# A change to a kernel

A Trainium2 kernel in Tile for eight cores. Each change is traced through the code before it is run; then its result is given, and at the end why.

## The inputs

From the reference program:

~~~python
D_MODEL = 2048
BATCH = 1
SEQ = 256
DEPTH = 2
N_MIXERS = 2
NORM_EPS = 1e-6
ATT_HEADS = 16
ATT_HEAD_DIM = D_MODEL // ATT_HEADS
ATT_WIDTH = ATT_HEADS * ATT_HEAD_DIM
MOBA_BLOCK = 256
MOBA_TOPK = 3
MOBA_QCHUNK = 16
ROPE_THETA = 10000.0
MLSTM_HEADS = 8
MLSTM_V_WIDTH = 2 * D_MODEL
MLSTM_V_DIM = MLSTM_V_WIDTH // MLSTM_HEADS
MLSTM_QK_DIM = MLSTM_V_DIM // 2
MLSTM_QK_WIDTH = MLSTM_HEADS * MLSTM_QK_DIM
MLSTM_CONV = 4
MLSTM_CHUNK = 64
MLSTM_IN_WIDTH = 2 * MLSTM_QK_WIDTH + 3 * MLSTM_V_WIDTH + 2 * MLSTM_HEADS
kernel_name = "hybrid_moba_mlstm_adaln"
_drawn_inputs = setup_float32
def setup_float32(seed: int = 0) -> dict:
    key = jax.random.key(0)
    ks = jax.random.split(key, 16)
    d = D_MODEL
    n_att = (DEPTH + 1) // 2
    n_ml = DEPTH // 2
    nrm = jax.random.normal
    x = nrm(ks[0], (BATCH, SEQ, d), jnp.float32)
    c = nrm(ks[1], (BATCH, d), jnp.float32)
    norm_w = 1.0 + 0.02 * nrm(ks[2], (DEPTH, d), jnp.float32)
    ada_w = nrm(ks[3], (DEPTH, d, 3 * d), jnp.float32) * d ** -0.5
    ada_b = 0.02 * nrm(ks[4], (DEPTH, 3 * d), jnp.float32)
    att_w_in = nrm(ks[5], (n_att, d, 4 * ATT_WIDTH), jnp.float32) * d ** -0.5
    att_q_norm = 1.0 + 0.02 * nrm(ks[6], (n_att, ATT_HEAD_DIM), jnp.float32)
    att_k_norm = 1.0 + 0.02 * nrm(ks[7], (n_att, ATT_HEAD_DIM), jnp.float32)
    att_w_out = nrm(ks[8], (n_att, ATT_WIDTH, d), jnp.float32) * ATT_WIDTH ** -0.5
    mlstm_w_in = nrm(ks[9], (n_ml, d, MLSTM_IN_WIDTH), jnp.float32) * d ** -0.5
    i_bias = 0.1 * nrm(ks[10], (n_ml, MLSTM_HEADS), jnp.float32)
    f_bias = 3.0 + 3.0 * jax.random.uniform(ks[11], (n_ml, MLSTM_HEADS), jnp.float32)
    mlstm_gate_b = jnp.concatenate([i_bias, f_bias], axis=-1)
    mlstm_conv_w = nrm(ks[12], (n_ml, MLSTM_CONV, 2 * MLSTM_QK_WIDTH), jnp.float32) * MLSTM_CONV ** -0.5
    mlstm_norm_w = 1.0 + 0.02 * nrm(ks[13], (n_ml, MLSTM_V_WIDTH), jnp.float32)
    mlstm_w_out = nrm(ks[14], (n_ml, MLSTM_V_WIDTH, d), jnp.float32) * MLSTM_V_WIDTH ** -0.5
    return {"x": x, "c": c, "norm_w": norm_w, "ada_w": ada_w, "ada_b": ada_b,
            "att_w_in": att_w_in, "att_q_norm": att_q_norm, "att_k_norm": att_k_norm,
            "att_w_out": att_w_out, "mlstm_w_in": mlstm_w_in, "mlstm_gate_b": mlstm_gate_b,
            "mlstm_conv_w": mlstm_conv_w, "mlstm_norm_w": mlstm_norm_w, "mlstm_w_out": mlstm_w_out}
def setup_float32(seed=0):
    import zlib
    import numpy as np
    out = dict(_drawn_inputs(seed))
    spreads = {}
    factors = {'norm_w': 6.063, 'att_q_norm': 8.0, 'att_k_norm': 8.0, 'mlstm_norm_w': 8.0}
    for name, (base, spread) in spreads.items():
        noise = np.random.default_rng([zlib.crc32(name.encode()), seed]).standard_normal(out[name].shape)
        drawn = base * np.exp(spread * noise) if base else spread * noise
        out[name] = __import__('jax').numpy.asarray(drawn.astype(out[name].dtype))
    for name, factor in factors.items():
        out[name] = (out[name] * factor).astype(out[name].dtype)
    return out
def setup_inputs():
    return {k: jnp.asarray(v).astype(jnp.bfloat16) for k, v in setup_float32(0).items()}
~~~

## The kernel

This version passes the check below.

~~~python
import numpy as np
import concourse.bass as bass
import concourse.masks as masks
from concourse import mybir
G8 = [list(range(8))]
BF, FP, F32 = mybir.dt.bfloat16, mybir.dt.float16, mybir.dt.float32
AF = mybir.ActivationFunctionType
OP = mybir.AluOpType
AX = mybir.AxisListType
EPS = 1e-6
SYNC = mybir.DependencyInfo(mybir.DependencyClass.Sync, mybir.DependencyReason.DATA)
def input_shard_spec():
    ax = ("core_a", "core_b", "hbm")
    return {"att_w_out": (None, None, ax), "mlstm_w_out": (None, None, ax)}
def _rope_tables():
    half = 64
    inv = 10000.0 ** (-np.arange(half, dtype=np.float32) / half)
    ang = np.arange(256, dtype=np.float32)[:, None] * inv[None, :].astype(np.float32)
    cos, sin = np.cos(ang), np.sin(ang)
    t = np.concatenate([cos, sin], -1).astype(np.float32)
    return np.ascontiguousarray(t.reshape(2, 128, 128).transpose(1, 0, 2))
def kernel(tc, ins, outs):
    nc = tc.nc
    V, S, T, P = nc.vector, nc.scalar, nc.tensor, nc.gpsimd
    pid = nc.sync.partition_id()
    out = outs[0]
    pools = []
    def pool(**k):
        p = (tc.psum_pool if k.pop("ps", False) else tc.sbuf_pool)(**k)
        pools.append(p)
        return p.__enter__()
    cp = pool(name="cp", bufs=1)
    wp = pool(name="wp", bufs=1)
    ap_ = pool(name="ap", bufs=1)
    tp = pool(name="tp", bufs=2)
    psA = pool(name="psA", bufs=4, ps=True)
    psB = pool(name="psB", bufs=4, ps=True)
    def acc():
        return psA.tile([128, 512], F32, name="acc", tag="acc")
    def pm(shape, dt=F32):
        return psB.tile(shape, dt, name="pm", tag="pm")
    identb = cp.tile([128, 128], BF, name="identb")
    masks.make_identity(nc, identb[:])
    identh = cp.tile([128, 128], FP, name="identh")
    masks.make_identity(nc, identh[:])
    ident = cp.tile([128, 128], F32, name="ident")
    masks.make_identity(nc, ident[:])
    maskb = cp.tile([128, 128], BF, name="maskb")
    masks.make_causal_mask(nc, maskb[:], -1e30)
    triU = cp.tile([128, 128], F32, name="triU")
    masks.make_upper_triangular(nc, triU[:], 1.0, True)
    ones = cp.tile([128, 128], F32, name="ones")
    V.memset(ones[:], 1.0)
    onesm = cp.tile([8, 128], F32, name="onesm")
    V.memset(onesm[:], 1.0 / 2048.0)
    onesb = cp.tile([128, 2], BF, name="onesb")
    V.memset(onesb[:], 1.0)
    onesr = cp.tile([1, 128], BF, name="onesr")
    V.memset(onesr[:], 1.0)
    zb = cp.tile([128, 512], BF, name="zb")
    V.memset(zb[:], 0.0)
    e10 = cp.tile([1, 2], BF, name="e10")
    V.memset(e10[:], 0.0)
    V.memset(e10[:, 0:1], 1.0)
    epst = cp.tile([128, 1], F32, name="epst")
    V.memset(epst[:], EPS)
    onet = cp.tile([128, 1], F32, name="onet")
    V.memset(onet[:], 1.0)
    S.preload_act_table_set("natural_log_exp_and_others")
    DEPTH = 4
    loads = []
    def load(o, i, depth=DEPTH):
        ld = nc.sync.dma_start(out=o, in_=i)
        if len(loads) >= depth:
            tc.add_manual_dep(ld.ins, loads[-depth].ins.name, SYNC, reason="pace")
        loads.append(ld)
    def small(o, i):
        nc.sync.dma_start(out=o, in_=i)
    xv = ins["x"][0].rearrange("(h p) c -> p h c", p=128)
    xt = ap_.tile([128, 2, 2048], BF, name="xt", tag="x8a")
    S.dma_start(out=xt[:, 0], in_=xv[:, 0])
    sm = cp.tile([48, 128], BF, name="sm")
    S.dma_start(out=sm[0:16], in_=ins["c"].rearrange("o (k p) -> (o k) p", p=128))
    S.dma_start(out=sm[16:48], in_=ins["norm_w"].rearrange("l (k p) -> (l k) p", p=128))
    adab = cp.tile([1, 2, 3, 256], BF, name="adab")
    qkr = cp.tile([1, 2, 128], BF, name="qkr")
    cw = cp.tile([8, 256], BF, name="cw")
    pidP = nc.gpsimd.partition_id()
    for g in range(2):
        P.dma_start(out=cw[4 * g : 4 * g + 4], in_=ins["mlstm_conv_w"][0][:, bass.ds(pidP * 256 + 2048 * g, 256)])
    P.dma_start(out=qkr[:, 0], in_=ins["att_q_norm"][:])
    P.dma_start(out=qkr[:, 1], in_=ins["att_k_norm"][:])
    ada = [ins["ada_w"][l].rearrange("(kt p) (g c) -> p kt g c", p=128, g=3) for l in range(2)]
    ass = [None, None]
    adg = [None, None]
    rope = tp.tile([128, 2, 128], F32, name="rope", bufs=1)
    early = [
        (rope[:], nc.inline_tensor(_rope_tables(), name="rope_tab")[:]),
        (adab[:], ins["ada_b"].rearrange("l (g c) -> l g c", g=3)[:, :, bass.ds(pid * 256, 256)].unsqueeze(0)),
    ]
    def load_ass(l):
        ass[l] = wp.tile([128, 16, 2, 256], BF, name="ass", tag="ass")
        for k in range(0, 16, 4):
            for g in range(2):
                load(ass[l][:, k : k + 4, g], ada[l][:, k : k + 4, g, bass.ds(pid * 256, 256)])
                if early and (k, g) > (0, 0):
                    small(*early.pop(0))
    def load_adg(l):
        adg[l] = wp.tile([128, 16, 256], BF, name="adg", tag="adg")
        for k in range(0, 16, 4):
            load(adg[l][:, k : k + 4], ada[l][:, k : k + 4, 2, bass.ds(pid * 256, 256)], 3)
    load_ass(0)
    load(xt[:, 1], xv[:, 1])
    w1a = wp.tile([128, 16, 2, 256], BF, name="w1a", tag="w1a")
    w1b = wp.tile([128, 16, 2, 256], BF, name="w1b", tag="w1b")
    w1v = ins["att_w_in"][0].rearrange("(kt p) (g c) -> p kt g c", p=128, g=4)
    nwr = cp.tile([1, 512], BF, name="nwr")
    gbr = cp.tile([128, 16], BF, name="gbr")
    oh = cp.tile([128, 8], F32, name="oh")
    xs = ap_.tile([128, 2, 256], BF, name="xs")
    smalls = [
        (oh[:], nc.inline_tensor(np.eye(8, dtype=np.float32).reshape(64), name="eye8")[bass.ds(pid * 8, 8)].partition_broadcast(128)),
        (gbr[:], ins["mlstm_gate_b"][0].partition_broadcast(128)),
        (nwr[:], ins["mlstm_norm_w"][:, bass.ds(pid * 512, 512)]),
    ]
    pieces = [(w1a, k, g, g) for k in range(0, 16, 4) for g in range(2)]
    pieces += [(w1b, k, g, 2 + g) for g in (1, 0) for k in range(0, 16, 4)]
    for n, (w, k, g, c) in enumerate(pieces):
        load(w[:, k : k + 4, g], w1v[:, k : k + 4, c, bass.ds(pid * 256, 256)], 3 if n < 4 else DEPTH)
        if smalls and n > 4:
            small(*smalls.pop(0))
    wo1 = wp.tile([128, 16, 256], BF, name="wo1")
    wo1v = ins["att_w_out"][0].rearrange("(kt p) c -> p kt c", p=128)
    for k in range(0, 16, 4):
        load(wo1[:, k : k + 4], wo1v[:, k : k + 4], 3)
    load_adg(0)
    small(xs[:], ins["x"][0].rearrange("(h p) c -> p h c", p=128)[:, :, bass.ds(pid * 256, 256)])
    load_ass(1)
    w2v = ins["mlstm_w_in"][0].rearrange("(kt p) c -> p kt c", p=128)
    wg = wp.tile([128, 16, 16], BF, name="wg")
    w2qk = wp.tile([128, 16, 512], BF, name="w2qk")
    w2v_ = wp.tile([128, 16, 512], BF, name="w2v")
    w2o = wp.tile([128, 16, 512], BF, name="w2o", tag="ass")
    w2z = wp.tile([128, 16, 512], BF, name="w2z", tag="w1a")
    def load_tok(n, w):
        for k in range(16):
            load(w[:, k : k + 1], w2v[:, k : k + 1, bass.ds(pid * 512 + 4096 * (n + 1), 512)], (1, 2, 3, 4)[k] if n == 0 and k < 4 else 6)
    load_tok(0, w2v_)
    load(wg[:], w2v[:, :, 16384:16400])
    for s in range(2):
        for k in range(0, 16, 2):
            load(w2qk[:, k : k + 2, s * 256 : s * 256 + 256], w2v[:, k : k + 2, bass.ds(pid * 256 + s * 2048, 256)], 6)
    load_tok(1, w2o)
    load_tok(2, w2z)
    load_adg(1)
    wo2 = wp.tile([128, 32, 256], BF, name="wo2", tag="w1b")
    wo2v = ins["mlstm_w_out"][0].rearrange("(kt p) c -> p kt c", p=128)
    for k in range(0, 32, 4):
        load(wo2[:, k : k + 4], wo2v[:, k : k + 4])
    def rsqrt(o, i, n, tmp):
        S.activation(tmp, i, AF.Ln, bias=epst[0 : i.shape[0]], scale=1.0 / n)
        return S.activation(o, tmp, AF.Exp, scale=-0.5)
    def gather(*groups):
        outs_ = [d for g in groups for d, _, _ in g]
        with tc.collective(replica_groups=G8, shared_outs=outs_, sems=len(groups)) as cc:
            ns = []
            for g, recv in zip(groups, cc.sems):
                n = 0
                for d, s, pat in g:
                    n += cc.remote_dma_broadcast_einops(d, s, remote_sem=recv, repeat=pat)
                ns.append(n)
            for g, recv, n in zip(groups, cc.sems, ns):
                cc.wait_inc(recv, n, acquire=[d for d, _, _ in g])
    cT = cp.tile([128, 48], F32, name="cT")
    ce = cp.tile([128, 16], F32, name="ce")
    ch = cp.tile([128, 16, 2], BF, name="ch")
    def c_prep():
        pt = pm([128, 48], BF)
        T.transpose(pt[:], sm[:], identb[0:48, 0:48])
        V.tensor_copy(cT[:], pt[:])
        S.activation(ce[:], cT[:, 0:16], AF.Exp, scale=-1.0)
        V.tensor_scalar_add(ce[:], ce[:], 1.0)
        V.reciprocal(ce[:], ce[:])
        V.tensor_mul(ce[:], ce[:], cT[:, 0:16])
        V.tensor_copy(ch[:, :, 0], ce[:])
        V.tensor_sub(ch[:, :, 1], ce[:], ch[:, :, 0])
    def ada_begin(nj, bias):
        ps = pm([128, nj, 2])
        T.matmul(ps[:], lhsT=zb[:, 0:128], rhs=zb[:, 0 : 2 * nj], start=True, stop=False, skip_group_check=True)
        for j in range(nj):
            T.matmul(ps[:, j], lhsT=bias(j), rhs=e10[:], start=False, stop=False, skip_group_check=True)
        return ps
    def ada_part(ps, w, nj, k0, k1):
        for kt in range(k0, k1):
            for j in range(nj):
                T.matmul(ps[:, j], lhsT=w(kt, j), rhs=ch[:, kt], start=False, stop=(kt == 15), skip_group_check=True)
    def ada_end(ps, nj):
        o = tp.tile([128, nj], F32, name="adac", tag="adac%d" % nj, bufs=2)
        V.tensor_reduce(o[:], ps[:], AX.X, OP.add)
        return o
    def ss_w(l):
        return lambda kt, j: ass[l][:, kt, j // 2, (j % 2) * 128 : (j % 2) * 128 + 128]
    def ss_begin(l):
        return ada_begin(4, lambda j: adab[:, l, j // 2, (j % 2) * 128 : (j % 2) * 128 + 128])
    def mod_end(l, ps):
        c = ada_end(ps, 4)
        allr = ap_.tile([128, 8, 4], F32, name="mall%d" % l)
        return allr, (allr[:], c[:], "R p f -> S p R f")
    def mod_cols(l, allr):
        a = cp.tile([128, 8, 2], F32, name="a%d" % l)
        V.scalar_tensor_tensor(
            a[:], allr[:, :, 2:4], 1.0, cT[:, 16 + 16 * l : 32 + 16 * l].rearrange("p (r j) -> p r j", j=2), OP.add, OP.mult
        )
        sh = cp.tile([128, 8, 2], F32, name="sh%d" % l)
        V.tensor_copy(sh[:], allr[:, :, 0:2])
        return a[:].rearrange("p r j -> p (r j)"), sh[:].rearrange("p r j -> p (r j)")
    def mod_gate(l):
        ps = ada_begin(2, lambda j: adab[:, l, 2, j * 128 : j * 128 + 128])
        ada_part(ps, lambda kt, j: adg[l][:, kt, j * 128 : j * 128 + 128], 2, 0, 16)
        return ada_end(ps, 2)
    xnT = ap_.tile([128, 16, 256], FP, name="xnT", tag="x8c")
    ssx = cp.tile([128, 2], F32, name="ssx")
    rsx = cp.tile([128, 2], F32, name="rsx")
    rtx = cp.tile([128, 2], F32, name="rtx")
    xns = [None, None]
    def xprep_sq(h):
        xn = ap_.tile([128, 2048], FP, name="xn%d" % h, tag="xn", bufs=2)
        S.activation(xn[:], xt[:, h], AF.Square, accum_out=ssx[:, h : h + 1])
        rsqrt(rsx[:, h : h + 1], ssx[:, h : h + 1], 2048, rtx[:, h : h + 1])
    def xprep_n(h):
        xns[h] = ap_.tile([128, 2048], FP, name="xnn%d" % h, tag="xn", bufs=2)
        V.tensor_scalar_mul(xns[h][:], xt[:, h], rsx[:, h : h + 1])
    def xtr(h, b):
        p = pm([128, 8, 128], FP)
        for k in range(8):
            T.transpose(p[:, k], xns[h][:, (b * 8 + k) * 128 : (b * 8 + k) * 128 + 128], identh[:])
        if h == 0 and b == 0:
            V.tensor_copy(xnT[:, 0:8, 0:128], p[:])
        elif h == 1:
            V.tensor_copy(xnT[:, b * 8 : b * 8 + 4, 128:256], p[:, 0:4])
            S.copy(xnT[:, b * 8 + 4 : b * 8 + 8, 128:256], p[:, 4:8])
        else:
            for c in range(0, 8, 4):
                S.copy(xnT[:, b * 8 + c : b * 8 + c + 4, h * 128 : h * 128 + 128], p[:, c : c + 4])
    hT = ap_.tile([128, 16, 256], FP, name="hT", tag="x8d")
    def h_norm(h, kts, e):
        c = slice(h * 128, h * 128 + 128)
        for kt in kts:
            if e == "A":
                S.activation(hT[:, kt, c], xnT[:, kt, c], AF.Identity, bias=sh0[:, kt : kt + 1], scale=a0[:, kt : kt + 1])
            else:
                (V if e == "V" else P).tensor_scalar(hT[:, kt, c], xnT[:, kt, c], a0[:, kt : kt + 1], sh0[:, kt : kt + 1], OP.mult, OP.add)
    qkw = cp.tile([128, 2, 128], F32, name="qkw")
    rC = [cp.tile([128, 2, 128], F32, name="rC%d" % h) for h in range(2)]
    rS = [cp.tile([128, 2, 128], F32, name="rS%d" % h) for h in range(2)]
    def rope_prep():
        p = pm([128, 256])
        T.matmul(p[:], lhsT=onesr[:], rhs=qkr[:].rearrange("o a d -> o (a d)"), start=True, stop=True)
        S.copy(qkw[:].rearrange("p a d -> p (a d)"), p[:])
    def rope_tab(h):
        co = rope[:, h, 0:64].unsqueeze(1).to_broadcast([128, 2, 64])
        si = rope[:, h, 64:128].unsqueeze(1).to_broadcast([128, 2, 64])
        for a in range(2):
            P.tensor_tensor(rC[h][:, a].rearrange("p (u d) -> p u d", u=2), co, qkw[:, a].rearrange("p (u d) -> p u d", u=2), OP.mult)
        P.tensor_tensor(rS[h][:, :, 0:64], si, qkw[:, :, 64:128], OP.mult)
        P.tensor_tensor(rS[h][:, :, 64:128], si, qkw[:, :, 0:64], OP.mult)
    xT = ap_.tile([128, 2, 256], BF, name="xT")
    def x_tr():
        p = pm([128, 2, 256], BF)
        for j in range(2):
            for h in range(2):
                T.transpose(p[:, j, h * 128 : h * 128 + 128], xs[:, h, j * 128 : j * 128 + 128], identb[:])
        V.tensor_copy(xT[:], p[:])
    def proj1(p, w, h, k0, k1):
        for kt in range(k0, k1):
            T.matmul(p, lhsT=hT[:, kt, h * 128 : h * 128 + 128], rhs=w(kt), start=kt == 0, stop=kt == 15)
    qkT, vS, szs, Prs, rss, PTs, pos = [[None, None] for _ in range(7)]
    SCL = 128.0**-0.5
    OT = [ap_.tile([128, 8, 2, 128], FP, name="OT%d" % h, tag="OT%d" % h) for h in range(2)]
    srqs = [None, None]
    def a_qk(h, pqk):
        qs = tp.tile([128, 4, 128], F32, name="qs", tag="b2", bufs=5)
        S.copy(qs[:].rearrange("p i d -> p (i d)"), pqk[:])
        ssq = tp.tile([128, 4], F32, name="ssq")
        rq = tp.tile([128, 4], F32, name="rq")
        rt = tp.tile([128, 4], F32, name="rt")
        junk = tp.tile([128, 128], BF, name="junk")
        for i in range(4):
            S.activation(junk[:], qs[:, i], AF.Square, accum_out=ssq[:, i : i + 1])
        rsqrt(rq[:], ssq[:], 128, rt[:])
        return qs, rq
    def a_qku(h, qs, rq):
        u1 = tp.tile([128, 4, 128], F32, name="u1", tag="b2", bufs=5)
        u2 = tp.tile([128, 4, 128], F32, name="u2", tag="b2", bufs=5)
        def v5(x):
            return x.rearrange("p (a i) d -> p a i d", a=2)
        def b5(x):
            return x.unsqueeze(2).to_broadcast([128, 2, 2, x.shape[-1]])
        V.tensor_tensor(v5(u1[:]), v5(qs[:]), b5(rC[h][:]), OP.mult)
        V.tensor_tensor(v5(u2[:, :, 0:64]), v5(qs[:, :, 64:128]), b5(rS[h][:, :, 0:64]), OP.mult)
        V.tensor_tensor(v5(u2[:, :, 64:128]), v5(qs[:, :, 0:64]), b5(rS[h][:, :, 64:128]), OP.mult)
        V.tensor_tensor(u1[:, 2:4, 0:64], u1[:, 2:4, 0:64], u2[:, 2:4, 0:64], OP.subtract)
        V.tensor_tensor(u1[:, 2:4, 64:128], u1[:, 2:4, 64:128], u2[:, 2:4, 64:128], OP.add)
        qu = tp.tile([128, 2, 128], FP, name="qu", bufs=1)
        V.tensor_tensor(qu[:, :, 0:64], u1[:, 0:2, 0:64], u2[:, 0:2, 0:64], OP.subtract)
        V.tensor_tensor(qu[:, :, 64:128], u1[:, 0:2, 64:128], u2[:, 0:2, 64:128], OP.add)
        srq = tp.tile([128, 2], F32, name="srq")
        kn = tp.tile([128, 2, 128], FP, name="kn", bufs=1)
        for i in range(2):
            S.activation(kn[:, i], u1[:, 2 + i], AF.Copy, scale=rq[:, 2 + i : 3 + i])
        V.tensor_scalar_mul(srq[:], rq[:, 0:2], SCL)
        srqs[h] = srq
        return qu, kn
    def a_tq(h, qn):
        pT = pm([128, 4, 128], FP)
        for i in range(4):
            T.transpose(pT[:, i], qn[i // 2][:, i % 2], identh[:])
        qkT[h] = ap_.tile([128, 4, 128], FP, name="qkT%d" % h)
        V.tensor_copy(qkT[h][:], pT[:])
    def a_s(h):
        nk = (h + 1) * 128
        pS = pm([128, 2, nk])
        for i in range(2):
            for kb in range(h + 1):
                r = pS[:, i, kb * 128 : kb * 128 + 128]
                if kb == h:
                    T.matmul(r, lhsT=identb[:], rhs=maskb[:], start=True, stop=False, skip_group_check=True)
                T.matmul(r, lhsT=qkT[h][:, i], rhs=qkT[kb][:, 2 + i], start=kb != h, stop=True, skip_group_check=True)
        nm = tp.tile([128, 2], F32, name="nm")
        V.tensor_reduce(nm[:], pS[:], AX.X, OP.max, negate=True)
        V.tensor_tensor(nm[:], nm[:], srqs[h][:], OP.mult)
        Pr = tp.tile([128, 2, 256], FP, name="Pr", bufs=1)
        rs = tp.tile([128, 2], F32, name="rs")
        for i in range(2):
            S.activation(Pr[:, i, 0:nk], pS[:, i], AF.Exp, bias=nm[:, i : i + 1], scale=srqs[h][:, i : i + 1], accum_out=rs[:, i : i + 1])
        Prs[h], rss[h] = Pr, rs
    def a_pt(h):
        pP = pm([128, 2, h + 1, 128], FP)
        for i in range(2):
            for kb in range(h + 1):
                T.transpose(pP[:, i, kb], Prs[h][:, i, kb * 128 : kb * 128 + 128], identh[:])
        PT = tp.tile([128, 2, 2, 128], FP, name="PT", bufs=1)
        V.tensor_copy(PT[:, :, 0 : h + 1], pP[:])
        PTs[h] = PT
        V.reciprocal(rss[h][:], rss[h][:])
    def a_z(h, pz):
        sz = tp.tile([128, 256], F32, name="sz", tag="s1", bufs=4)
        zr = tp.tile([128, 256], F32, name="zr", tag="s1", bufs=4)
        S.activation(sz[:], pz[:, 0:256], AF.Exp, scale=-1.0)
        V.tensor_scalar(sz[:], sz[:], 1.0, 1e19, OP.add, OP.min)
        szs[h] = (zr, sz, pz)
    def a_zl(h):
        zr, sz, pz = szs[h]
        S.activation(sz[:], sz[:], AF.Ln)
        S.activation(sz[:], sz[:], AF.Exp, scale=-1.0)
    def a_z2(h):
        zr, sz, pz = szs[h]
        V.tensor_tensor(zr[:], sz[:], pz[:, 0:256], OP.mult)
        szs[h] = zr
    def a_v(h, pv):
        vS[h] = ap_.tile([128, 2, 128], FP, name="vS%d" % h)
        S.copy(vS[h][:], pv[:, 0:256].rearrange("p (i d) -> p i d", i=2))
    def a_pv(h):
        po = pm([128, 2, 128])
        for i in range(2):
            for kb in range(h + 1):
                T.matmul(po[:, i], lhsT=PTs[h][:, i, kb], rhs=vS[kb][:, i], start=kb == 0, stop=kb == h)
        og = tp.tile([128, 2, 128], FP, name="og", bufs=1)
        for i in range(2):
            V.scalar_tensor_tensor(og[:, i], po[:, i], rss[h][:, i : i + 1], szs[h][:, i * 128 : i * 128 + 128], OP.mult, OP.mult)
        return og
    def a_og(h, og):
        pO = pm([128, 2, 128], FP)
        for i in range(2):
            T.transpose(pO[:, i], og[:, i], identh[:])
        ogT = tp.tile([128, 2, 128], FP, name="ogT")
        S.copy(ogT[:], pO[:])
        return [(OT[h][:], ogT[:], "R p j f -> S p R j f")]
    x1 = [ap_.tile([128, 2, 128], FP, name="x1_%d" % h) for h in range(2)]
    X1 = [ap_.tile([128, 8, 2, 128], FP, name="X1_%d" % h, tag="xn", bufs=2) for h in range(2)]
    SSR = [ap_.tile([8, 128], F32, name="SSR%d" % h) for h in range(2)]
    pys = [None, None]
    def out1_mm(h, js=(0, 1)):
        if 0 in js:
            pys[h] = pm([128, 2, 128])
        py = pys[h]
        for j in js:
            for kt in range(16):
                T.matmul(py[:, j], lhsT=wo1[:, kt, j * 128 : j * 128 + 128], rhs=OT[h][:, kt // 2, kt % 2], start=kt == 0, stop=kt == 15)
    def out1_fin(h, g0):
        py = pys[h]
        for j in range(2):
            V.scalar_tensor_tensor(x1[h][:, j], py[:, j], g0[:, j : j + 1], xT[:, j, h * 128 : h * 128 + 128], OP.mult, OP.add)
        sq = tp.tile([128, 2, 128], BF, name="sq", bufs=1)
        V.tensor_tensor(sq[:], x1[h][:], x1[h][:], OP.mult)
        pr = pm([1, 128])
        for j in range(2):
            T.matmul(pr[:], lhsT=onesb[:, 0:1], rhs=sq[:, j], start=j == 0, stop=j == 1)
        row = tp.tile([1, 128], F32, name="ssrow", bufs=1)
        V.tensor_copy(row[:], pr[:])
        return [(X1[h][:], x1[h][:], "R p j f -> S p R j f"), (SSR[h][:], row[:], "R p f -> S (R p) f")]
    h1t = ap_.tile([128, 16, 256], FP, name="h1T", tag="x8d")
    h1T = [h1t[:, :, h * 128 : h * 128 + 128] for h in range(2)]
    rBs = [None, None]
    def norm2_r(h):
        pms = pm([128, 128])
        T.matmul(pms[:], lhsT=onesm[:], rhs=SSR[h][:], start=True, stop=True)
        rt = tp.tile([128, 128], F32, name="rBt", bufs=1)
        S.activation(rt[:], pms[:], AF.Ln, bias=epst[:])
        rB = tp.tile([128, 1, 128], FP, name="rB")
        S.activation(rB[:, 0], rt[:], AF.Exp, scale=-0.5)
        rBs[h] = rB
    n2ts = [None, None]
    def norm2_t(h):
        X = X1[h][:].rearrange("p r j f -> p (r j) f")
        n2ts[h] = []
        for c in range(4):
            if c % 2 == 0:
                tt = tp.tile([128, 8, 128], FP, name="n2t", tag="b2", bufs=5)
            t = tt[:, (c % 2) * 4 : (c % 2) * 4 + 4]
            V.tensor_tensor(t, X[:, c * 4 : c * 4 + 4], rBs[h][:].to_broadcast([128, 4, 128]), OP.mult)
            n2ts[h].append(t)
    def norm2(h, a1, sh1, c0=0, c1=4):
        for c in range(c0, c1):
            t = n2ts[h][c]
            for k in range(4):
                kt = c * 4 + k
                if kt % 8 in (3, 5, 7):
                    S.activation(h1T[h][:, kt], t[:, k], AF.Identity, bias=sh1[:, kt : kt + 1], scale=a1[:, kt : kt + 1])
                else:
                    V.tensor_scalar(h1T[h][:, kt], t[:, k], a1[:, kt : kt + 1], sh1[:, kt : kt + 1], OP.mult, OP.add)
    qkraw = ap_.tile([128, 4, 260], FP, name="qkraw")
    V.memset(qkraw[:, :, 0:4], 0.0)
    mq = [ap_.tile([128, 4, 128], FP, name="mq%d" % h) for h in range(2)]
    v2 = [ap_.tile([128, 512], FP, name="v2_%d" % h) for h in range(2)]
    wgs = cp.tile([128, 16, 2], BF, name="wgs")
    gb = cp.tile([128, 2], F32, name="gb")
    cwT = cp.tile([128, 2, 8], F32, name="cwT")
    nwb = cp.tile([128, 512], F32, name="nwb")
    def prep2_w():
        t = tp.tile([128, 16, 2, 8], F32, name="wgt", tag="s1", bufs=4)
        V.tensor_tensor(t[:], wg[:].rearrange("p k (g r) -> p k g r", g=2), oh[:].unsqueeze(1).unsqueeze(1).to_broadcast([128, 16, 2, 8]), OP.mult)
        with nc.allow_low_precision("one-hot selection, exact"):
            V.tensor_reduce(wgs[:], t[:], AX.X, OP.add)
    def prep2():
        p = pm([128, 2, 8], BF)
        for j in range(2):
            T.transpose(p[:, j], cw[:, j * 128 : j * 128 + 128], identb[0:8, 0:8])
        V.tensor_copy(cwT[:], p[:])
    def prep2_n():
        t2 = tp.tile([128, 2, 8], F32, name="gbt", bufs=1)
        V.tensor_tensor(t2[:], gbr[:].rearrange("p (g r) -> p g r", g=2), oh[:].unsqueeze(1).to_broadcast([128, 2, 8]), OP.mult)
        V.tensor_reduce(gb[:], t2[:], AX.X, OP.add)
    def prep2_nw():
        p = pm([128, 512])
        T.matmul(p[:], lhsT=onesr[:], rhs=nwr[:], start=True, stop=True)
        S.activation(nwb[:], p[:], AF.Copy, scale=0.25)
    pq2, pv2, pg2, po2, pz2 = [None] * 2, [None] * 2, [None] * 2, [None] * 2, [None] * 2
    def proj_qk(h, t0, t1):
        if t0 == 0:
            pq2[h] = acc()
        for t in range(t0, t1):
            for kt in range(16):
                T.matmul(pq2[h][:, t * 128 : t * 128 + 128], lhsT=w2qk[:, kt, t * 128 : t * 128 + 128], rhs=h1T[h][:, kt], start=kt == 0, stop=kt == 15)
        if t1 == 4:
            S.copy(qkraw[:, :, 4 + h * 128 : 132 + h * 128], pq2[h][:].rearrange("p (t f) -> p t f", t=4))
    def mm_tok(p, h, w, k0, k1, c0=0, c1=512):
        for kt in range(k0, k1):
            T.matmul(p[:, 0 : c1 - c0], lhsT=h1T[h][:, kt], rhs=w[:, kt, c0:c1], start=kt == 0, stop=kt == 15)
    def v_fin(h, p):
        S.copy(v2[h][:], p[:])
    lfs, Bs, negM, dA = [None] * 2, [None] * 2, [None] * 2, [None] * 2
    gs, nfs, Ds = [None] * 2, [None] * 2, [None] * 2
    pgs = [None] * 2
    def gates_mm(h):
        pgs[h] = pm([128, 2])
        for kt in range(16):
            T.matmul(pgs[h][:], lhsT=h1T[h][:, kt], rhs=wgs[:, kt], start=kt == 0, stop=kt == 15)
    def gates_a(h):
        pg = pgs[h]
        g = tp.tile([128, 2], F32, name="g")
        V.tensor_tensor(g[:], pg[:], gb[:], OP.add)
        nf = tp.tile([128, 1], F32, name="nf")
        V.scalar_tensor_tensor(nf[:], g[:, 1:2], -1.0, g[:, 1:2], OP.mult, OP.min)
        S.activation(nf[:], nf[:], AF.Exp)
        S.activation(nf[:], nf[:], AF.Ln, bias=onet[:])
        lf = cp.tile([128, 1], F32, name="lf%d" % h)
        lfs[h] = lf
        gs[h] = g
        V.scalar_tensor_tensor(lf[:], g[:, 1:2], 0.0, nf[:], OP.min, OP.subtract)
    def gates_b(h):
        g = gs[h]
        pb = pm([128, 1])
        T.matmul(pb[:], lhsT=triU[:], rhs=lfs[h][:], start=True, stop=h == 0)
        if h == 1:
            T.matmul(pb[:], lhsT=ones[:], rhs=lfs[0][:], start=False, stop=True)
        B = cp.tile([128, 1], F32, name="B%d" % h)
        Bs[h] = B
        V.tensor_copy(B[:], pb[:])
        a = tp.tile([128, 1], F32, name="a")
        V.tensor_tensor(a[:], g[:, 0:1], B[:], OP.subtract)
        dA[h] = cp.tile([128, 128], F32, name="dA%d" % h)
        V.tensor_scalar_mul(dA[h][:], ident[:], a[:])
    def gates_c(h):
        pa = pm([128, (h + 1) * 128])
        for kb in range(h + 1):
            r = pa[:, kb * 128 : kb * 128 + 128]
            T.matmul(r, lhsT=ones[:], rhs=dA[kb][:], start=True, stop=kb != h, skip_group_check=True)
            if kb == h:
                T.matmul(r, lhsT=identb[:], rhs=maskb[:], start=False, stop=True, skip_group_check=True)
        nM = cp.tile([128, 1], F32, name="nM%d" % h)
        negM[h] = nM
        V.tensor_reduce(nM[:], pa[:], AX.X, OP.max, negate=True)
        V.tensor_scalar_min(nM[:], nM[:], 0.0)
        D = tp.tile([128, 256], F32, name="D")
        S.activation(D[:, 0 : (h + 1) * 128], pa[:], AF.Exp, bias=nM[:])
        Ds[h] = D
    dgw = wp.tile([128, 2, 2, 4, 128], FP, name="dgw")
    def conv_prep(j0):
        for j in range(j0, j0 + 1):
            for g in range(2):
                for k in range(4):
                    V.tensor_scalar_mul(dgw[:, g, j, k], identh[:], cwT[:, j, g * 4 + k : g * 4 + k + 1])
    def conv(h):
        p = pm([128, 4, 128])
        for t in range(4):
            for k in range(4):
                T.matmul(p[:, t], lhsT=dgw[:, t // 2, t % 2, k], rhs=qkraw[:, t, 1 + k + h * 128 : 129 + k + h * 128], start=k == 0, stop=k == 3)
        e = tp.tile([128, 4, 128], F32, name="cve", tag="b2", bufs=5)
        S.activation(e[:], p[:], AF.Exp, scale=-1.0)
        V.tensor_scalar(e[:], e[:], 1.0, 1e19, OP.add, OP.min)
        S.activation(e[:], e[:], AF.Ln)
        S.activation(e[:], e[:], AF.Exp, scale=-1.0)
        V.tensor_tensor(mq[h][:], p[:], e[:], OP.mult)
    pre1, pre2, STs, dens, SDs = [[None] * 2 for _ in range(5)]
    last_exp = [None]
    def m_s(h):
        D = Ds[h]
        nk = (h + 1) * 128
        ps = pm([128, nk])
        for kb in range(h + 1):
            for t in range(2):
                T.matmul(ps[:, kb * 128 : kb * 128 + 128], lhsT=mq[h][:, t], rhs=mq[kb][:, 2 + t], start=t == 0, stop=t == 1, skip_group_check=True)
        SD = tp.tile([128, 256], BF, name="SD", bufs=1)
        den = tp.tile([128, 1], F32, name="den")
        V.scalar_tensor_tensor(SD[:, 0:nk], ps[:], 1.0 / 16.0, D[:, 0:nk], OP.mult, OP.mult, accum_out=den[:])
        SDs[h], dens[h] = SD, den
        ebm = tp.tile([128, 1], F32, name="ebm")
        V.tensor_tensor(ebm[:], negM[h][:], Bs[h][:], OP.subtract)
        S.activation(ebm[:], ebm[:], AF.Exp)
        V.scalar_tensor_tensor(den[:], den[:], -1.0, den[:], OP.mult, OP.max)
        V.tensor_tensor(den[:], den[:], ebm[:], OP.max)
        V.reciprocal(den[:], den[:])
    def m_t(h):
        pT = pm([128, h + 1, 128], BF)
        for kb in range(h + 1):
            T.transpose(pT[:, kb], SDs[h][:, kb * 128 : kb * 128 + 128], identb[:])
        ST = tp.tile([128, 2, 128], BF, name="ST", bufs=1)
        V.tensor_copy(ST[:, 0 : h + 1], pT[:])
        STs[h] = ST
    def m_n(h):
        pn = pm([128, 512])
        for kb in range(h + 1):
            T.matmul(pn[:], lhsT=STs[h][:, kb], rhs=v2[kb][:], start=kb == 0, stop=kb == h)
        inv = dens[h]
        ssn = tp.tile([128, 1], F32, name="ssn")
        junk = tp.tile([128, 512], BF, name="junkn", tag="s1", bufs=4)
        S.activation(junk[:], pn[:], AF.Square, scale=inv[:], accum_out=ssn[:])
        r = tp.tile([128, 1], F32, name="rr")
        rt = tp.tile([128, 1], F32, name="rrt")
        last_exp[0] = rsqrt(r[:], ssn[:], 512, rt[:])
        V.tensor_tensor(r[:], r[:], inv[:], OP.mult)
        pre1[h] = tp.tile([128, 512], F32, name="pre1", tag="b2", bufs=5)
        V.scalar_tensor_tensor(pre1[h][:], pn[:], r[:], nwb[:], OP.mult, OP.mult)
    OT2 = [ap_.tile([128, 2, 8, 2, 128], FP, name="OT2_%d" % h, tag="x8" + "ac"[h]) for h in range(2)]
    def o_gate(h, p):
        th = tp.tile([128, 512], F32, name="tho", tag="b2", bufs=5)
        t = S.activation(th[:], p[:], AF.Tanh, scale=0.5)
        tc.add_manual_dep(t.ins, last_exp[0].ins.name, SYNC, reason="table order")
        pre2[h] = tp.tile([128, 512], F32, name="pre2", tag="b2", bufs=5)
        V.scalar_tensor_tensor(pre2[h][:], th[:], 1.0, pre1[h][:], OP.add, OP.mult)
    def z_gate(h, c, p):
        cs = slice(c * 256, c * 256 + 256)
        th = tp.tile([128, 256], F32, name="thz", tag="s1", bufs=4)
        S.activation(th[:], p[:, 0:256], AF.Tanh, scale=0.5)
        tz = tp.tile([128, 256], F32, name="tz", tag="s1", bufs=4)
        V.tensor_tensor(tz[:], p[:, 0:256], pre2[h][:, cs], OP.mult)
        og = tp.tile([128, 256], FP, name="og2")
        V.scalar_tensor_tensor(og[:], th[:], 1.0, tz[:], OP.add, OP.mult)
        return og
    ogT2s = [None, None]
    def z_tr(h, c, og):
        if c == 0:
            ogT2s[h] = tp.tile([128, 4, 128], FP, name="ogT2")
        pT = pm([128, 2, 128], FP)
        for t in range(2):
            T.transpose(pT[:, t], og[:, t * 128 : t * 128 + 128], identh[:])
        S.copy(ogT2s[h][:, c * 2 : c * 2 + 2], pT[:])
    def z_gather(h):
        gather([(OT2[h][:, c], ogT2s[h][:, c * 2 : c * 2 + 2], "R p j f -> S p R j f") for c in range(2)])
    x1tok = [ap_.tile([128, 256], FP, name="x1tok%d" % h) for h in range(2)]
    def x1_tok(h):
        p = pm([128, 256], FP)
        for j in range(2):
            T.transpose(p[:, j * 128 : j * 128 + 128], x1[h][:, j], identh[:])
        S.copy(x1tok[h][:], p[:])
    G1B = cp.tile([128, 256], F32, name="G1B")
    g1s = [None]
    def gate1_mm():
        g1s[0] = mod_gate(1)
    def gate1_b():
        g1 = g1s[0]
        p = pm([128, 256])
        ds = [tp.tile([128, 128], F32, name="dg") for _ in range(2)]
        for j in range(2):
            V.tensor_scalar_mul(ds[j][:], ident[:], g1[:, j : j + 1])
        for j in range(2):
            T.matmul(p[:, j * 128 : j * 128 + 128], lhsT=ones[:], rhs=ds[j][:], start=True, stop=True)
        V.tensor_copy(G1B[:], p[:])
    kts2 = [(c, r, j) for c in range(2) for r in range(8) for j in range(2)]
    def out2_mm(h, p, k0, k1, c0, c1):
        for n in range(k0, k1):
            c, r, j = kts2[n]
            T.matmul(p, lhsT=OT2[h][:, c, r, j], rhs=wo2[:, r * 4 + c * 2 + j, c0:c1], start=n == 0, stop=n == 31)
    Fs = [None, None]
    def out2_fin(h, p, c0, c1):
        n = c1 - c0
        f = tp.tile([128, 256], F32, name="f", tag="s1", bufs=4)
        V.tensor_tensor(f[:, 0:n], p, G1B[:, c0:c1], OP.mult)
        fb = tp.tile([128, 256], BF, name="fb", bufs=2)
        V.tensor_tensor(fb[:, 0:n], f[:, 0:n], x1tok[h][:, c0:c1], OP.add)
        if c0 == 0:
            Fs[h] = ap_.tile([128, 256 // n, 8, n], BF, name="F%d" % h, tag="OT%d" % h)
        F = Fs[h][:, c0 // n]
        gather([(F, fb[:, 0:n], "R p f -> S p R f")])
        nc.sync.dma_start(out=out[0, h * 128 : h * 128 + 128, :].rearrange("p (r f) -> p r f", r=8)[:, :, c0:c1], in_=F)
    def wqk(kt):
        return w1a[:, kt]
    def wz(kt):
        return w1b[:, kt, 1]
    def wv(kt):
        return w1b[:, kt, 0]
    def region(*e):
        o = tc.manual_schedule(engines={getattr(mybir.EngineType, x) for x in e})
        o.__enter__()
        return o
    def warm(n):
        p = pm([128, 512])
        for _ in range(n):
            T.matmul(p[:], lhsT=zb[:, 0:128], rhs=zb[:], start=True, stop=True, skip_group_check=True)
    order = region("PE", "DVE", "Activation", "Pool")
    c_prep()
    xprep_sq(0)
    ps0 = ss_begin(0)
    ada_part(ps0, ss_w(0), 4, 0, 4)
    rope_prep()
    rope_tab(0)
    xprep_n(0)
    xtr(0, 0)
    xtr(0, 1)
    ada_part(ps0, ss_w(0), 4, 4, 12)
    ada_part(ps0, ss_w(0), 4, 12, 16)
    mall, g = mod_end(0, ps0)
    prep2()
    gather([g])
    conv_prep(0)
    warm(7)
    a0, sh0 = mod_cols(0, mall)
    xprep_sq(1)
    h_norm(0, range(0, 8), "V")
    rope_tab(1)
    xprep_n(1)
    h_norm(0, range(8, 16, 2), "V")
    h_norm(0, range(9, 16, 2), "A")
    pqA = acc()
    proj1(pqA[:], wqk, 0, 0, 4)
    proj1(pqA[:], wqk, 0, 4, 8)
    xtr(1, 0)
    xtr(1, 1)
    proj1(pqA[:], wqk, 0, 8, 16)
    h_norm(1, range(0, 8), "V")
    h_norm(1, range(8, 16), "P")
    pqB = acc()
    proj1(pqB[:], wqk, 1, 0, 2)
    prep2_n()
    uA = a_qku(0, *a_qk(0, pqA))
    pzA = acc()
    proj1(pzA[:, 0:256], wz, 0, 0, 4)
    proj1(pqB[:], wqk, 1, 2, 4)
    proj1(pzA[:, 0:256], wz, 0, 4, 8)
    proj1(pqB[:], wqk, 1, 4, 5)
    proj1(pzA[:, 0:256], wz, 0, 8, 12)
    a_tq(0, uA)
    prep2_nw()
    proj1(pzA[:, 0:256], wz, 0, 12, 16)
    a_z(0, pzA)
    proj1(pqB[:], wqk, 1, 5, 6)
    a_s(0)
    pvA = acc()
    proj1(pvA[:, 0:256], wv, 0, 0, 4)
    a_zl(0)
    a_z2(0)
    proj1(pqB[:], wqk, 1, 6, 7)
    proj1(pvA[:, 0:256], wv, 0, 4, 8)
    proj1(pqB[:], wqk, 1, 7, 8)
    a_pt(0)
    proj1(pvA[:, 0:256], wv, 0, 8, 16)
    a_v(0, pvA)
    proj1(pqB[:], wqk, 1, 8, 10)
    ogA = a_pv(0)
    conv_prep(1)
    proj1(pqB[:], wqk, 1, 10, 13)
    gather(a_og(0, ogA))
    proj1(pqB[:], wqk, 1, 13, 16)
    uB = a_qku(1, *a_qk(1, pqB))
    pzB = acc()
    proj1(pzB[:, 0:256], wz, 1, 0, 16)
    a_z(1, pzB)
    g0 = mod_gate(0)
    a_tq(1, uB)
    a_zl(1)
    x_tr()
    out1_mm(0, (0,))
    a_s(1)
    a_z2(1)
    out1_mm(0, (1,))
    gx = out1_fin(0, g0)
    pvB = acc()
    proj1(pvB[:, 0:256], wv, 1, 0, 10)
    a_pt(1)
    proj1(pvB[:, 0:256], wv, 1, 10, 16)
    a_v(1, pvB)
    ps1 = ss_begin(1)
    ada_part(ps1, ss_w(1), 4, 0, 8)
    ogB = a_pv(1)
    ada_part(ps1, ss_w(1), 4, 8, 16)
    mall, g = mod_end(1, ps1)
    gB = a_og(1, ogB)
    gather(gx, [g], gB)
    norm2_r(0)
    norm2_t(0)
    warm(5)
    a1, sh1 = mod_cols(1, mall)
    norm2(0, a1, sh1, 0, 2)
    pv = acc()
    mm_tok(pv, 0, w2v_, 0, 4)
    out1_mm(1)
    norm2(0, a1, sh1, 2, 3)
    mm_tok(pv, 0, w2v_, 4, 8)
    gx = out1_fin(1, g0)
    gather(gx)
    norm2(0, a1, sh1, 3, 4)
    mm_tok(pv, 0, w2v_, 8, 16)
    v_fin(0, pv)
    prep2_w()
    order.__exit__(None, None, None)
    order = region("PE")
    gates_mm(0)
    gates_a(0)
    norm2_r(1)
    norm2_t(1)
    norm2(1, a1, sh1)
    proj_qk(0, 0, 2)
    pv = acc()
    mm_tok(pv, 1, w2v_, 0, 16)
    v_fin(1, pv)
    gates_b(0)
    proj_qk(1, 0, 2)
    gates_c(0)
    gates_mm(1)
    gates_a(1)
    proj_qk(0, 2, 4)
    gates_b(1)
    proj_qk(1, 2, 3)
    conv(0)
    proj_qk(1, 3, 4)
    gates_c(1)
    poA = acc()
    mm_tok(poA, 0, w2o, 0, 2)
    conv(1)
    mm_tok(poA, 0, w2o, 2, 8)
    m_s(0)
    x1_tok(0)
    mm_tok(poA, 0, w2o, 8, 12)
    m_t(0)
    m_s(1)
    mm_tok(poA, 0, w2o, 12, 16)
    m_n(0)
    poB = acc()
    mm_tok(poB, 1, w2o, 0, 3)
    m_t(1)
    x1_tok(1)
    mm_tok(poB, 1, w2o, 3, 7)
    m_n(1)
    mm_tok(poB, 1, w2o, 7, 16)
    o_gate(0, poA)
    o_gate(1, poB)
    pz = acc()
    mm_tok(pz, 0, w2z, 0, 16, 0, 256)
    z0 = z_gate(0, 0, pz)
    pz = acc()
    mm_tok(pz, 0, w2z, 0, 16, 256, 512)
    z1 = z_gate(0, 1, pz)
    gate1_mm()
    z_tr(0, 0, z0)
    pz = acc()
    mm_tok(pz, 1, w2z, 0, 8, 0, 256)
    z_tr(0, 1, z1)
    z_gather(0)
    mm_tok(pz, 1, w2z, 8, 16, 0, 256)
    gate1_b()
    z0 = z_gate(1, 0, pz)
    pz = acc()
    mm_tok(pz, 1, w2z, 0, 12, 256, 512)
    z_tr(1, 0, z0)
    mm_tok(pz, 1, w2z, 12, 16, 256, 512)
    z1 = z_gate(1, 1, pz)
    pA = acc()
    out2_mm(0, pA[:, 0:256], 0, 8, 0, 256)
    z_tr(1, 1, z1)
    z_gather(1)
    out2_mm(0, pA[:, 0:256], 8, 32, 0, 256)
    out2_fin(0, pA[:, 0:256], 0, 256)
    pB = acc()
    out2_mm(1, pB[:, 0:256], 0, 32, 0, 256)
    out2_fin(1, pB[:, 0:256], 0, 256)
    order.__exit__(None, None, None)
    for p_ in reversed(pools):
        p_.__exit__(None, None, None)
~~~

## The check

Each version is built for the chip and then run in the instruction-level simulator with its race detector on. The run must end, and the outputs must be finite and agree with the reference within bounds. A version can fail by a data race, a semaphore race, a deadlock, NaN or inf, wrong values, a read of memory that it has not written, or a refusal by the build. The simulator fills memory that was never written with NaN and refuses most reads of bytes that still belong to an earlier tile. Tile gives a tile its slot at its first write; tiles of one tag take their slots in the order in which the code first writes them, while other ready work may be reordered; a deadlock over slots is found when the kernel is built. The race detector takes semaphore waits and drains, with what follows from them, as order. Queue order serves between TensorE's matmuls and transposes, except in the row-tile case below; on another engine it does not order a compute instruction's write after an earlier compute instruction's read, whatever the distance. It also counts as data races, when nothing orders them, two engines on one PSUM bank and 32-partition quadrant, reads included; two matmuls from different row tiles of one tiling mode into one bank and quadrant; and two Pool instructions in which different Q7 cores both read or both write the same 16 partitions, the cores being counted from each operand's start partition. A wait on an engine's compute instruction covers its earlier compute instructions. Most reads of SBUF or PSUM bytes last written under another tensor's name are refused, padding included.

## Change 1, to the kernel above

~~~diff
--- before.py
+++ after.py
@@ -102,7 +102,7 @@
         ass[l] = wp.tile([128, 16, 2, 256], BF, name="ass", tag="ass")
         for k in range(0, 16, 4):
             for g in range(2):
-                load(ass[l][:, k : k + 4, g], ada[l][:, k : k + 4, g, bass.ds(pid * 256, 256)])
+                load(ass[l][:, k : k + 4, g], ada[l][:, k : k + 4, g, bass.ds(pid * 256, 256)], 4 + l)
                 if early and (k, g) > (0, 0):
                     small(*early.pop(0))
     def load_adg(l):
@@ -735,11 +735,17 @@
     ogB = a_pv(1)
     ada_part(ps1, ss_w(1), 4, 8, 16)
     mall, g = mod_end(1, ps1)
-    gB = a_og(1, ogB)
-    gather(gx, [g], gB)
-    norm2_r(0)
-    norm2_t(0)
-    warm(5)
+    with tc.collective(replica_groups=G8, shared_outs=[X1[0][:], SSR[0][:], mall[:], OT[1][:]], sems=3) as cc:
+        n0 = [cc.remote_dma_broadcast_einops(d, s, remote_sem=cc.sems[0], repeat=pat) for d, s, pat in gx]
+        n1 = cc.remote_dma_broadcast_einops(*g[:2], remote_sem=cc.sems[1], repeat=g[2])
+        cc.wait_inc(cc.sems[0], sum(n0), acquire=[d for d, _, _ in gx])
+        norm2_r(0)
+        norm2_t(0)
+        gB = a_og(1, ogB)
+        n2 = cc.remote_dma_broadcast_einops(*gB[0][:2], remote_sem=cc.sems[2], repeat=gB[0][2])
+        cc.wait_inc(cc.sems[1], n1, acquire=[mall[:]])
+        cc.wait_inc(cc.sems[2], n2, acquire=[OT[1][:]])
+    warm(4)
     a1, sh1 = mod_cols(1, mall)
     norm2(0, a1, sh1, 0, 2)
     pv = acc()
@@ -755,44 +761,44 @@
     prep2_w()
     order.__exit__(None, None, None)
     order = region("PE")
-    gates_mm(0)
-    gates_a(0)
     norm2_r(1)
+    proj_qk(0, 0, 2)
     norm2_t(1)
     norm2(1, a1, sh1)
-    proj_qk(0, 0, 2)
     pv = acc()
     mm_tok(pv, 1, w2v_, 0, 16)
     v_fin(1, pv)
-    gates_b(0)
-    proj_qk(1, 0, 2)
-    gates_c(0)
+    gates_mm(0)
+    gates_a(0)
+    proj_qk(0, 2, 4)
     gates_mm(1)
     gates_a(1)
-    proj_qk(0, 2, 4)
+    proj_qk(1, 0, 2)
+    gates_b(0)
+    conv(0)
     gates_b(1)
-    proj_qk(1, 2, 3)
-    conv(0)
-    proj_qk(1, 3, 4)
+    proj_qk(1, 2, 4)
+    gates_c(0)
     gates_c(1)
     poA = acc()
-    mm_tok(poA, 0, w2o, 0, 2)
+    mm_tok(poA, 0, w2o, 0, 4)
     conv(1)
-    mm_tok(poA, 0, w2o, 2, 8)
+    mm_tok(poA, 0, w2o, 4, 8)
     m_s(0)
     x1_tok(0)
-    mm_tok(poA, 0, w2o, 8, 12)
+    mm_tok(poA, 0, w2o, 8, 14)
     m_t(0)
+    mm_tok(poA, 0, w2o, 14, 16)
+    poB = acc()
+    mm_tok(poB, 1, w2o, 0, 2)
     m_s(1)
-    mm_tok(poA, 0, w2o, 12, 16)
     m_n(0)
-    poB = acc()
-    mm_tok(poB, 1, w2o, 0, 3)
+    mm_tok(poB, 1, w2o, 2, 8)
     m_t(1)
     x1_tok(1)
-    mm_tok(poB, 1, w2o, 3, 7)
+    mm_tok(poB, 1, w2o, 8, 11)
     m_n(1)
-    mm_tok(poB, 1, w2o, 7, 16)
+    mm_tok(poB, 1, w2o, 11, 16)
     o_gate(0, poA)
     o_gate(1, poB)
     pz = acc()
~~~

### Trace

1. The hunks in order.
 - `load_ass`: the pacing depth becomes `4 + l`, so 4 for layer 0 and 5 for layer 1. It touches DMA order into tag `ass`.
 - The three-group `gather(gx, [g], gB)` becomes an open-coded collective with three semaphores. `norm2_r(0)`, `norm2_t(0)` and `a_og(1, ogB)` now run inside it. It touches `X1[0]`, `SSR[0]`, `mall`, `OT[1]`, and tags `pm`, `b2`, `rB`, `ogT`. `warm(5)` becomes `warm(4)`.
 - In the PE-only region, gates, projections, convolutions and the `m_*` steps are reordered. It touches tags `acc`, `pm`, `b2`, `g`, `nf`, `a`, `D`, `SD`, `ST`.

2. Pacing. `load` runs `if len(loads) >= depth` and ties the new DMA to `loads[-depth]`. For l = 0 the value equals `DEPTH`. For l = 1 each of the eight pieces waits on the load five back, always an earlier entry. Does data safety rest on this edge? Pieces go to disjoint ranges of a `bufs=1` tile; its slot comes free after the last `ada_part(ps0, ...)`, an edge that Tile adds apart from pacing. Token loads after the first four already use depth 6. The pacing edges alone make no cycle, since every one of them points backwards.

3. Collective, counts. The old helper summed the return of each send per group. Now `n0` is a list with two entries, for `X1[0]` and `SSR[0]`, and the wait is on `sum(n0)` of `cc.sems[0]`. `g` is a three-tuple, so `*g[:2]` gives destination and source and `g[2]` the pattern. `gB` is a one-element list, and `gB[0][:2]` with `gB[0][2]` matches. Each semaphore serves one group and gets one wait. `shared_outs` names all four destinations. No semaphore is met by another group's increments.

4. Collective, cross-core order. Could `norm2_r(0)` wait for data that a peer sends only later? Its matmul reads `SSR[0]`, sent by every core from `gx`. That comes from `out1_fin(0, g0)`, whose code stands before the collective, and both `gx` sends and the `g` send are issued ahead of the first wait. So every core emits group 0 without needing anything received in this collective. Then `a_og` transposes `ogB`, local data, and its result goes out on `sems[2]`. On PE the order is pms matmul, then transposes; on Activation, Ln and Exp of `rB`, then the `ogT` copy. All depend on group 0 only. Group 2 is late on every core alike, so the waits close without a cycle.

5. Reads inside the collective. `norm2_r` reads `SSR[0]` and `norm2_t` reads `X1[0]`; both follow `wait_inc(cc.sems[0], ..., acquire=[d for d, _, _ in gx])`, which names exactly those two. `mall` is read in `mod_cols(1, mall)`, after its acquire and the exit. `OT[1]` is read in `out1_mm(1)`, later again. The source `ogT` is written by `S.copy(ogT[:], pO[:])` before its send, under that name. How the builder treats compute between sends is not printed; nothing printed forbids it.

6. Slots there. `pm` order changes from pO, pms to pms, pO. Four slots exist; earlier holders `po` (read by `og`) and `ps1` (read by `adac`) are freed by DVE instructions already issued. `n2t` takes two `b2` slots of five, whose older holders qs, u1, u2 of h = 1 have been consumed. `ogT` has two buffers for two uses. `warm(4)` writes a tile that nothing reads, so it only shortens PE work.

7. PE region, `acc`. First writes are now pv(0), pq2[0], pv(1), pq2[1], poA, poB. With four slots, poA takes pv(0)'s slot, freed by `v_fin(0, pv)`; poB can take pv(1)'s, freed by `v_fin(1, pv)`, whose matmuls precede it on PE. The coverage is complete: poA 0–4, 4–8, 8–14, 14–16; poB 0–2, 2–8, 8–11, 11–16. `proj_qk` covers 0–2 and 2–4 for both halves, so the copy fires under `t1 == 4`. Within a pq2 bank each t group finishes before the next one's start. The Trainium skill states that a first matmul clears the bank's bits, not its data, so completed groups survive.

8. Values before use. `conv(0)` reads `qkraw` columns 1 to 131: zeros at 1–3 and the copy at 4–131, issued from `proj_qk(0, 2, 4)`, now ahead of it. `conv(1)` reads 129 to 259, filled after `proj_qk(1, 2, 4)`, also ahead. The first `proj_qk(0, 0, 2)` uses only `h1T[0]`; every user of `h1T[1]` follows `norm2(1, a1, sh1)`. `gates_b(0)` and `gates_b(1)` follow both `gates_a` calls, so `lfs` and `gs` are set. `gates_c(1)` needs `dA[0]` and `dA[1]`, both made. `gates_mm(0)` still follows `prep2_w()`, which writes `wgs`.

9. `pm` ring in the region: pms1, pgs0, pgs1, pb0, conv0, pb1, pa0, pa1, conv1, ps0, x1tok0, pT0, ps1, pn0, pT1, x1tok1, pn1. Taking some of them against the fourth before, which is the most that each can need: for conv0 it is pms1, freed by the Ln; for pb1 pgs0, freed by `gates_a(0)`; for pa1 pb0, freed by `gates_b(0)`; for conv1 conv0, freed by the `mq[0]` product; for ps1 conv1, freed by `mq[1]`; for pn0 ps0, freed by `SD`. None of these readers needs a later PE instruction. `g`, `nf`, `a`, `D` have two buffers for two halves.

10. Single-buffer tiles. Is SD(1) written while SD(0) still waits for a reader queued behind it on PE? `m_t(0)` transposes SD(0) before `m_s(1)`, as printed. ST(1) is written in `m_t(1)`, after `m_n(0)` reads ST(0). Good on both. `m_s(1)` now before `m_n(0)` touches `den`, two buffers, and `dens[0]` keeps its own.

11. `b2` order in the region: two n2t, cve0, cve1, pre1(0), pre1(1), tho0, pre2(0), tho1, pre2(1); unchanged, and each fifth-back holder dies without later help. `last_exp[0]` is still set by `m_n(1)` before `o_gate`.

12. Weighing. The riskiest new access is the read of `SSR[0]` and `X1[0]` inside the open collective, closed by the group-0 `wait_inc` with its acquire list. The slot rings turn without a cycle and every moved read follows its write. A pass is forecast; the remaining doubt is in the collective's handling of a send after an inner wait.

Verdict before the run: it passes the check (chance of passing: 86 in 100).

### Result

The version passed the check.

## Why change 1 passed

A near version read memory that it had not written, or went out of bounds:

~~~text
concourse.bass_interp.WorkerFailure: Worker process crashed during simulation: 1 (exit code 1), 2 (exit code 1), 3 (exit code 1), 4 (exit code 1), 5 (exit code 1), 6 (exit code 1), 7 (exit code 1), 8 (exit code 1)
Worker 1 raised RuntimeError: Attempt to read data for sbuf tensor SSR0_333 (id: 62) accessed memory that's uninitialized
(The other workers' errors are in this exception's `raised`, and on stderr.)
~~~

From that version to this one:

~~~diff
--- before.py
+++ after.py
@@ -736,8 +736,14 @@
     ada_part(ps1, ss_w(1), 4, 8, 16)
     mall, g = mod_end(1, ps1)
-    norm2_r(0)
-    norm2_t(0)
-    gB = a_og(1, ogB)
-    gather(gx, [g], gB)
+    with tc.collective(replica_groups=G8, shared_outs=[X1[0][:], SSR[0][:], mall[:], OT[1][:]], sems=3) as cc:
+        n0 = [cc.remote_dma_broadcast_einops(d, s, remote_sem=cc.sems[0], repeat=pat) for d, s, pat in gx]
+        n1 = cc.remote_dma_broadcast_einops(*g[:2], remote_sem=cc.sems[1], repeat=g[2])
+        cc.wait_inc(cc.sems[0], sum(n0), acquire=[d for d, _, _ in gx])
+        norm2_r(0)
+        norm2_t(0)
+        gB = a_og(1, ogB)
+        n2 = cc.remote_dma_broadcast_einops(*gB[0][:2], remote_sem=cc.sems[2], repeat=gB[0][2])
+        cc.wait_inc(cc.sems[1], n1, acquire=[mall[:]])
+        cc.wait_inc(cc.sems[2], n2, acquire=[OT[1][:]])
     warm(4)
     a1, sh1 = mod_cols(1, mall)
~~~

The place most easily broken is the read of `SSR[0]` by `norm2_r(0)`, and of `X1[0]` by `norm2_t(0)`, while the collective is still open. Their bytes come only from the broadcasts listed in `gx`. What keeps it right is `cc.wait_inc(cc.sems[0], sum(n0), acquire=[d for d, _, _ in gx])`, printed before both calls. The declaration itself holds no engine; it makes this core's later reads of exactly those two buffers wait until `sems[0]` has its full count.

The near version ran `norm2_r(0)` and `norm2_t(0)` ahead of `gather(gx, [g], gB)`. At that point neither the sends nor the acquire had been issued, so the matmul with `rhs=SSR[h][:]` had no producer to wait for. The simulator reported "sbuf tensor SSR0_333 ... accessed memory that's uninitialized", which names that buffer. The rule is that a read of an acquired buffer waits for the count only if it comes later in the code than the acquire.

The later send of `OT[1]` is safe because every core issues its group 0 sends ahead of the first wait and without needing it, and `mall` and `OT[1]` are read only after their own acquires. That the near version would read stale or arbitrary bytes on a chip is likely, not run.

The trace in hindsight. The forecast was right. Step 5 decided it: the acquire list names exactly `SSR[0]` and `X1[0]`, ahead of both reads. Step 9's `pm` ring stands on recount. Step 6 names the wrong holders: counted four back, pms and pO take the `pm` slots of `pr` and pP, and counted five back, the two `n2t` tiles take the `b2` slots of u1 and u2 of h = 0. All four were read by instructions earlier in the code, so its conclusion stands. In step 10, `m_s(1)` stood before `m_n(0)` already, so that order is not new. Steps 5 and 12 left open how compute and a send after an inner wait are treated; the pass and the rule above close that: the declaration executes nothing and binds later, not earlier, accesses to the acquired buffers.

To carry over. When compute is moved ahead of or inside an open collective, check that the `wait_inc` whose `acquire=` names each received buffer is printed before the first read of it.
